# A change to a kernel

A Trainium2 kernel in raw Bass. Each change is traced through the code before it is run; then its result is given, and at the end why.

## The inputs

From the reference program:

~~~python
D_MODEL = 1024
BATCH = 1
SEQ = 512
DEPTH = 1
CONV_WIDTH = 512
CONV_KERNEL = 31
N_HEADS = 8
HEAD_K = 64
HEAD_V = 64
KEY_DIM = N_HEADS * HEAD_K
VAL_DIM = N_HEADS * HEAD_V
SHORT_CONV = 4
CHUNK = 64
N_GROUPS = 4
EXPERTS_PER_GROUP = 8
N_EXPERTS = N_GROUPS * EXPERTS_PER_GROUP
TOP_K = 2
D_EXPERT = 256
EPS = 1e-6
IN_SPLITS = (2 * CONV_WIDTH, KEY_DIM, KEY_DIM, VAL_DIM, VAL_DIM, N_HEADS, N_HEADS, D_MODEL, D_MODEL)
D_IN = 2 * CONV_WIDTH + 2 * KEY_DIM + 2 * VAL_DIM + 2 * N_HEADS + 2 * D_MODEL
kernel_name = 'hybrid_conformer_gdn_hiermoe'
_drawn_inputs = setup_inputs
def setup_inputs(seed: int = 0) -> dict:
    key = jax.random.key(seed)
    ks = jax.random.split(key, 24)
    L = DEPTH
    def nrm(k, shape, scale):
        return jax.random.normal(k, shape, dtype=jnp.float32) * scale
    def gain(k, shape):
        return 1.0 + 0.01 * jax.random.normal(k, shape, dtype=jnp.float32)
    dt = jnp.exp(jax.random.uniform(ks[12], (L, N_HEADS), minval=np.log(1e-3), maxval=np.log(1e-1)))
    return {
        'x': nrm(ks[0], (BATCH, SEQ, D_MODEL), 1.0),
        'norm_mix_gain': gain(ks[1], (L, D_MODEL)),
        'w_in': nrm(ks[2], (L, D_MODEL, D_IN), D_MODEL ** -0.5),
        'conv_dw_w': nrm(ks[3], (L, CONV_KERNEL, CONV_WIDTH), CONV_KERNEL ** -0.5),
        'conv_dw_b': nrm(ks[4], (L, CONV_WIDTH), 0.01),
        'conv_ln_gain': gain(ks[5], (L, CONV_WIDTH)),
        'conv_ln_bias': nrm(ks[6], (L, CONV_WIDTH), 0.01),
        'w_conv_out': nrm(ks[7], (L, CONV_WIDTH, D_MODEL), CONV_WIDTH ** -0.5),
        'gdn_conv_w': nrm(ks[8], (L, SHORT_CONV, 2 * KEY_DIM + VAL_DIM), SHORT_CONV ** -0.5),
        'gdn_a_log': jnp.log(jax.random.uniform(ks[9], (L, N_HEADS), minval=1.0, maxval=16.0)),
        'gdn_dt_bias': jnp.log(jnp.expm1(dt)),
        'gdn_norm_gain': gain(ks[10], (L, HEAD_V)),
        'w_gdn_out': nrm(ks[11], (L, VAL_DIM, D_MODEL), VAL_DIM ** -0.5),
        'w_out': nrm(ks[13], (L, D_MODEL, D_MODEL), D_MODEL ** -0.5),
        'norm_ffn_gain': gain(ks[14], (L, D_MODEL)),
        'w_router_group': nrm(ks[15], (L, D_MODEL, N_GROUPS), D_MODEL ** -0.5),
        'b_router_group': nrm(ks[16], (L, N_GROUPS), 0.01),
        'w_router_expert': nrm(ks[17], (L, D_MODEL, N_EXPERTS), D_MODEL ** -0.5),
        'b_router_expert': nrm(ks[18], (L, N_EXPERTS), 0.01),
        'w_expert_gate': nrm(ks[19], (L, N_EXPERTS, D_MODEL, D_EXPERT), D_MODEL ** -0.5),
        'w_expert_up': nrm(ks[20], (L, N_EXPERTS, D_MODEL, D_EXPERT), D_MODEL ** -0.5),
        'w_expert_down': nrm(ks[21], (L, N_EXPERTS, D_EXPERT, D_MODEL), D_EXPERT ** -0.5),
        'final_norm_gain': gain(ks[22], (D_MODEL,)),
    }
def setup_inputs(seed=0):
    import zlib
    import numpy as np
    out = dict(_drawn_inputs(seed))
    spreads = {}
    factors = {'norm_mix_gain': 3.958,
     'conv_dw_b': 3.702,
     'conv_ln_gain': 5.928,
     'conv_ln_bias': 6.505,
     'gdn_norm_gain': 3.866,
     'norm_ffn_gain': 3.301,
     'b_router_group': 5.264,
     'b_router_expert': 3.43,
     'final_norm_gain': 5.655}
    for name, (base, spread) in spreads.items():
        noise = np.random.default_rng([zlib.crc32(name.encode()), seed]).standard_normal(out[name].shape)
        drawn = base * np.exp(spread * noise) if base else spread * noise
        out[name] = __import__('jax').numpy.asarray(drawn.astype(out[name].dtype))
    for name, factor in factors.items():
        out[name] = (out[name] * factor).astype(out[name].dtype)
    return out
~~~

## The kernel

This version passes the check below. Parts that the changes do not touch are left out, as marked.

~~~python
from contextlib import ExitStack
import concourse.bass as bass
from concourse import mybir
F32 = mybir.dt.float32
FR = mybir.dt.float32r
I32 = mybir.dt.int32
ACT = mybir.ActivationFunctionType
ALU = mybir.AluOpType
AX = mybir.AxisListType
P = 128
EPS = 1e-6
NEG = -1e30
# ... lines 13 to 19 left out
    def tell(self, ins, name, by=1):
# ... lines 21 to 23 left out
def hybrid_layer(nc, a, out, h2_rows, y_rows, h2T_keep, CAP):
    _, T, D = a["x"].shape
    KT = D // P
    NT = T // P
# ... lines 28 to 31 left out
    VD = a["w_gdn_out"].shape[1]
# ... lines 33 to 35 left out
    NG = a["w_router_group"].shape[2]
    NE = a["w_router_expert"].shape[2]
    EG = NE // NG
    DE = a["w_expert_gate"].shape[3]
    JE = DE // P
# ... lines 41 to 47 left out
    REST = CAP - NARROW
# ... lines 49 to 52 left out
    EXTRA = NE
# ... lines 54 to 59 left out
    NR = NG + NE
# ... lines 61 to 66 left out
    with ExitStack() as ctx:
        S = Signals(nc, ctx)
        tell = S.tell
        def wait(eng, name, n):
            if not isinstance(n, int) or n > 0:
                eng.wait_ge(S[name], n)
# ... lines 73 to 78 left out
        def take(n):
            top[0] += n
            assert top[0] <= ARENA, top[0]
            return top[0] - n
        def at(off, *shape):
            n = 1
            for s in shape:
                n *= s
            v = arena[:, off:off + n]
            if len(shape) == 1:
                return v
            names = "abcd"[:len(shape)]
            return v.rearrange(f"p ({' '.join(names)}) -> p {' '.join(names)}", **dict(zip(names[1:], shape[1:])))
# ... lines 92 to 100 left out
        R_ZG = take(NT * VD)
        assert top[0] - R_RING >= 6 * ESLOT
        R_UP = take(CF * (T + TAPS - 1))
        R_ACC = take(CF * T)
        R_TMP = take(4 * T)
        def parts(name, off, *shape, dt=FR):
            n = 1
            for d in shape:
                n *= d
            with ExitStack() as below:
                if off > 0:
                    below.enter_context(nc.sbuf_tensor(f"{name}_below", [P, off], F32))
                v = below.enter_context(nc.sbuf_tensor(name, [P, n], dt))[:, :]
            names = "abcd"[:len(shape)]
            return v.rearrange(f"p ({' '.join(names)}) -> p {' '.join(names)}", **dict(zip(names[1:], shape[1:])))
        h_hi = parts("h_hi", R_HT, KT, T)
        h_lo = parts("h_lo", R_SIG + KT * T, KT, T)
        WP = KT * P
        NSL = 4
        o_parts = [R_RING + 2 * WSLOT, R_RING + 2 * WSLOT + 2 * WP, R_U, R_U + 2 * WP]
        w_hi = [parts(f"w_hi{i}", o, WP) for i, o in enumerate(o_parts)]
        w_lo = [parts(f"w_lo{i}", o + WP, WP) for i, o in enumerate(o_parts)]
        u_hi, u_lo = parts("u_hi", R_UP, CF, T), parts("u_lo", R_ACC, CF, T)
        o_hi, o_lo = parts("o_hi", R_KDEC, NP, T), parts("o_lo", R_VTOK, NT, NP, P)
        BP = CF * P
        b_hi = [parts(f"b_hi{i}", R_QK + 2 * i * BP, CF, P) for i in range(2)]
        b_lo = [parts(f"b_lo{i}", R_QK + (2 * i + 1) * BP, CF, P) for i in range(2)]
        ab_hi = parts("ab_hi", R_ZG + D + T, KT, 2 * H)
        ab_lo = parts("ab_lo", R_ZG + D + T + KT * 2 * H, KT, 2 * H)
        y_hi, y_lo = ([parts(f"y{n}{i}", o + i * KT // 2 * T, KT // 2, T) for i in range(2)]
                      for n, o in (("hi", R_QKT), ("lo", R_SIG)))
        wo_hi = [[parts(f"wo{hf}_hi{i}", o, KT // 2, HALF) for i, o in enumerate(oo)]
                 for hf, oo in enumerate(((R_VTOK, R_KDEC), (R_QK + 2 * NP * T // 2, R_ZG)))]
        wo_lo = [[parts(f"wo{hf}_lo{i}", o + i * KT // 2 * HALF, KT // 2, HALF) for i in range(2)]
# ... lines 135 to 140 stand in the diff
        dwstage = at(R_KDEC, CW)
        gcstage = at(R_VTOK, 3 * VD)
        abT = at(R_ZG + D, T)
        vT = at(R_SIG + NP * T, NP, T)
        MT = at(R_SIG, H, NT, P)
        Tm = at(R_UP, GRP, NT, P)
        Xm = at(R_TMP, GRP, NT, P)
        pick = at(R_U + GRP * T, SB - 1, P)
        sig = [at(R_SIG, KT, T), at(R_QKT, KT, T)]
        yT = sig[0]
        kT = at(R_QK, NP, T)
        qT = at(R_QK + NP * T, NP, T)
        vtok = at(R_VTOK, NT, VD)
        kdec = at(R_KDEC, NT, VD)
        qkT = at(R_QKT, H, NT, P)
        cacc = [at(R_QKT + i * T, T) for i in range(3)]
        U = at(R_U, H, NT, P)
        zgT = at(R_ZG, NP, T)
        NSTG = 2
        stage = [at(R_ZG + i * T, T) for i in range(NSTG)]
# ... lines 161 to 165 left out
        dec = [at(R_TMP + (2 + i) * T, NT, P) for i in range(2)]
        sq = [at(R_TMP + i * T, T) for i in range(2)]
        sgl = [at(R_TMP + (2 + i) * T, T) for i in range(2)]
        rbuf, vn, o_t, o_s = (at(R_TMP + i * T, T) for i in range(4))
        lsq = [at(R_ZG + (NSTG + i) * T, T) for i in range(2)]
# ... lines 171 to 173 left out
        triu_s = at(take(P), P)
        tril_s = at(take(P), P)
        ones = at(take(P), P)
# ... lines 177 to 184 left out
        assert R_REC + HG * SB <= R_MASK + 7 * P + 24 - HG * SB
# ... lines 186 to 209 left out
        wd = [at(o + 2 * EPART, JE, D) for o in slot_at]
        assert slot_at[-1] + ESLOT <= R_ZG and EPART == JE * D
        R_Y = R_ZG
        ysb = [at(R_Y + i * D, D) for i in range(2)]
        R_S2 = R_RING + 2 * WSLOT
        assert R_Y + 2 * D <= R_UP
# ... lines 216 to 220 left out
        o2 = R_S2 + 2 * D + KT * NR + NL - NR
        assert o2 + D <= R_RING + 3 * WSLOT
        R_HE = (R_UP + 3 * D, R_MASK)
        heT_x = at(R_MASK + D, KT, REST)
        heT = [at(o, KT, CAP) for o in R_HE]
        heT_p = [at(o, KT, 2 * NARROW) for o in R_HE]
        NHS = 3
        hs = [at(R_UP + i * D, D) for i in range(NHS)]
        h2T = at(R_RING + WSLOT, KT, T)
        h2T_all = at(slot_at[5], KT, T)
        h2 = at(R_UP, NT, D)
        rt = R_TMP
        NRT = NT * NE
        def rte(i):
            return at(rt + i * NRT, NT, NE)
        lg = at(rt + 10 * NRT, NT, NR)
        le, oh1, oh2, pos, Mx, cov, rtmp, desc, rtmp2 = (rte(i) for i in range(9))
# ... lines 238 to 245 stand in the diff
        tie_col, e_col, half_col, key_col, rank = (at(R_SORT + 6 * NE + i, 1) for i in range(5))
        rows_r = at(R_SORT + 6 * NE + 5, 2, NE)
        rows_e = at(R_SORT + 8 * NE + 5, 2, CAP)
        both_e = at(R_SORT + 8 * NE + 5 + 2 * CAP, 2, 2, NARROW)
        assert R_SORT + 8 * NE + 5 + 2 * CAP + 4 * NARROW <= R_Y + 2 * D
        ridx = at(R_UP + NT * D, 2, NE)
        assert NT * D + 2 * NE <= CF * (2 * T + TAPS - 1)
        ohg = at(rt + 10 * NRT + NT * NR, NT, NG)
        dg = at(rt + 10 * NRT + NT * NR + NT * NG, NT, NG)
        rbias = at(rt + 10 * NRT + NT * NR + 2 * NT * NG, NR)
        descg = at(rt + 10 * NRT + NT * NR + 2 * NT * NG + NR, NT, NG)
        ovf = at(rt + 10 * NRT + NT * NR + 3 * NT * NG + NR, 2)
        e0 = rt + 10 * NRT + NT * NR + 3 * NT * NG + NR + 2
        assert e0 == R_E0 and o2 == R_O2 and 2 * DE <= 5 * NRT
        hidT = at(R_E0, JE, CAP)
        hidT_n = at(R_E0, JE, NARROW)
# ... lines 262 to 267 stand in the diff
        ohid = at(R_UP, JE, T)
        zero = at(R_ZG, D)
        gath = [at(R_EXP + 2 * c * D, 2, D) for c in range(NT)]
        bank = [ctx.enter_context(nc.psum_tensor(f"bank{i}", [P, 512], F32))[:, :] for i in range(8)]
        steps = list(range(NFIX)) + [EXTRA] + list(range(NFIX, NE))
        NSTEP = len(steps)
        step_of = {s: i for i, s in enumerate(steps)}
        def outs(i):
            return i + 1 + sum(s in BROAD for s in steps[:i + 1])
        def rows_of(s):
            return CAP if s in WIDE else REST if s == EXTRA else NARROW
        def slot_of(s):
            return HOME[step_of[s] % NSLOT]
        def nth_load(s):
            return step_of[s] // NSLOT + 1
        groups = [(0, 1), (2, 3), (4, 5), (EXTRA,)]
        XG = 3
        col_of = {s: HOME[s] for s in range(NFIX)}
        col_of[EXTRA] = NFIX // 2
        idx_col = {g: HOME[groups[g][0]] - NFIX // 2 for g in range(XG)}
        idx_col[XG] = NFIX // 2
        for s in range(NFIX, NE):
            if s in WIDE:
                col_of[s] = idx_col[len(groups)] = NFIX + WIDE.index(s)
                groups.append((s,))
            elif groups[-1][0] in BROAD or len(groups[-1]) == 2:
                col_of[s] = idx_col[len(groups)] = NW + sum(g[0] >= NFIX and len(g) == 2 for g in groups)
                groups.append((s,))
            else:
                col_of[s] = col_of[s - 1] + NPAIR
                groups[-1] += (s,)
        group_of = {s: g for g, members in enumerate(groups) for s in members}
        assert sorted(col_of[s] for s in range(NE) if s >= NFIX) == list(range(NFIX, NE))
        ring_of = {g: g - (g > XG) for g in range(len(groups)) if g != XG}
        in_ring = {r: g for g, r in ring_of.items()}
        def size_of(g):
            return sum(rows_of(s) for s in groups[g])
# ... lines 305 to 354 left out
        def _(pe):
# ... lines 356 to 402 left out
            def proj_half(half, chunk, f, name, freed_by, fam):
                s = cidx[chunk] * NPC + f
                if half == 0:
# ... lines 406 to 410 left out
                for k in range(half * KT // 2, (half + 1) * KT // 2):
                    ins = split_product(b[:], (wh[:, k, :], wl[:, k, :]), (h_hi[:, k, :], h_lo[:, k, :]), k == 0,
                                        k == KT - 1)
                if half == 1:
# ... lines 415 to 443 left out
            ins = pe.matmul(b[:, SC:2 * SC], ones, gt.rearrange("p a b -> p (a b)"), start=True, stop=True)
# ... lines 445 to 456 left out
            def gate_half(half, g, m):
                proj_half(half, f"g{'cd'[g]}{m // NP}", m % NP, ("gate", g, m), ("gate_ready", (1 - g) * KT + m + 1),
# ... lines 459 to 462 left out
            def zg_half(half, f):
                proj_half(half, "zg", f, ("zg", f), ("zg_silu", f + 1), "zg_mm")
# ... lines 465 to 640 left out
            halves = [(half, m) for m in range(KT) for half in range(2)]
            def scan_gate():
                half, m = halves.pop(0)
                gate_half(half, 0, m)
# ... lines 645 to 715 left out
            def copied(c, half):
                if (c, half) == (NT - 2, 0):
                    return "h2_ready", NT
                return "h2T_ready", 2 * c + half + (c < NT - 2)
            def h2_tile(c):
                for half in range(2):
                    b = begin(("h2T", c, half), copied(c, half))
                    wait(pe, *normed(c))
                    for k in range(4):
                        ins = pe.transpose(b[:, k * P:(k + 1) * P],
                                           h2[:, c, :].rearrange("p (q k) -> p k q", k=KT)[:, 4 * half + k, :], ident)
                    end(ins, ("h2T", c, half), "route_mm")
            def logits_tile(c):
# ... lines 729 to 734 left out
                for k in range(KT):
                    if k % KH == 0:
                        wait(pe, *copied(c, k // KH))
# ... lines 738 to 741 left out
                for c in range(NT):
                    b = begin(("wo", c, hf), ("x1_ready", p * NT + c + 1))
                    for m in range(KT):
                        if c == 0:
                            wait(pe, "w_lo_v", NPC + 4 * p + m // 2 + 1)
                        if c == 0 and p == 0:
                            wait(pe, "br_lo", CF + m + 1)
                        i, k = divmod(m, KT // 2)
                        ins = split_product(b[:], [y[i][:, k, c * P:(c + 1) * P] for y in (y_hi, y_lo)],
                                            [w[hf][i][:, k, :] for w in (wo_hi, wo_lo)], m == 0, m == KT - 1)
                    end(ins, ("wo", c, hf), "wo_mm")
                    if p == 1 and c > 0:
                        h2_tile(c - 1)
                    if p == 1 and c > 1:
                        logits_tile(c - 2)
            logits_tile(NT - 2)
            h2_tile(NT - 1)
# ... lines 759 to 769 stand in the diff
                pe.matmul(b[:, 0:NE], ones, Mx[:, c, :], start=(c == 0), stop=(c == NT - 1))
            for c in range(NT):
                ins = pe.matmul(b[0:NE, NE:NE + 1], Mx[:, c, :], ones[:, 0:1], start=(c == 0), stop=(c == NT - 1))
            end(ins, "count", "route_mm")
# ... lines 774 to 780 stand in the diff
            end(ins, "rows", "route_mm")
            b = begin("order", ("sorted", 2), 5)
            wait(pe, "perm_ready", 2)
            pe.matmul(b[0:1, 0:NE], e_col[0:NE, :], perm[0:NE, :], start=True, stop=True)
            ins = pe.matmul(b[:, NE:2 * NE], ones[0:NE, :], on_diag[0:NE, :], start=True, stop=True)
            end(ins, "order", "route_mm")
            b = begin("rows_e", ("perm_ready", 5), 6)
            wait(pe, "perm_ready", 3)
            for q in range(2):
                ins = pe.transpose(b[0:NE, q * CAP:(q + 1) * CAP], rows_r[0:CAP, q, :], ident[0:CAP, 0:CAP])
            end(ins, "rows_e", "route_mm")
            b = begin("sorted", ("sorted", 8), 7)
            wait(pe, "perm_ready", 5)
            for q in range(2):
                pe.matmul(b[0:REST, 4 * NE + q:4 * NE + q + 1], rows_e[0:NE, q, NARROW:CAP], perm[0:NE, 0:1], start=True,
                          stop=True)
            for q in range(2):
                pe.matmul(b[:, q * NE:(q + 1) * NE], both_e[0:NE, q, :, :].rearrange("p a b -> p (a b)"), perm[0:NE, :],
                          start=True, stop=True)
            for q in range(2):
                ins = pe.matmul(b[0:CAP, (2 + q) * NE:(3 + q) * NE], rows_e[0:NE, q, :], perm[0:NE, :], start=True,
                                stop=True)
            end(ins, "sorted", "route_mm")
            for b in range(5):
                wait(pe, *used[b])
# ... lines 806 to 820 stand in the diff
                n = rows_of(s)
# ... lines 822 to 827 stand in the diff
                        continue
                    for t in range(2):
                        ins = pe.matmul(o[t * NARROW:(t + 1) * NARROW, 0:DE],
                                        heT_p[ring_of[g] % 2][:, k, lo:lo + NARROW], w[:, 1 - t, k, :],
                                        start=(k == 0), stop=(k == KT - 1))
                ins.then_inc(S["ex_gu"], 1)
            def ex_ht(i):
                n = rows_of(steps[i])
                wait(pe, "ex_hid", i + 1)
                wait(pe, "hidT", i)
                for m in range(JE):
                    ins = pe.transpose(bank[4][:, m * n:(m + 1) * n],
                                       hid[0:n, :].rearrange("p (q m) -> p m q", m=JE)[:, m, :], ident[0:n, 0:n])
                ins.then_inc(S["ex_ht"], 1)
            def ex_dn(i):
                s = steps[i]
                wait(pe, "hidT", i + 1)
                wait(pe, f"ld_d{slot_of(s)}", 16 * nth_load(s))
                if s in BROAD or (i > 0 and steps[i - 1] in BROAD):
                    wait(pe, "ex_y", outs(i - 1))
                elif i > 1:
                    wait(pe, "ex_y", outs(i - 2))
                n, w = rows_of(s), wd[slot_of(s)]
                if s in BROAD:
                    for hf in range(NH2):
                        for m in range(JE):
                            ins = pe.matmul(bank[6 + hf][0:n, :], (hidT_x if s == EXTRA else hidT)[:, m, :],
                                            w[:, m, hf * HALF:(hf + 1) * HALF], start=(m == 0), stop=(m == JE - 1))
                        ins.then_inc(S["ex_d"], 1)
                else:
                    for m in range(JE):
                        for hf in range(NH2):
                            ins = pe.matmul(bank[6 + i % 2][hf * NARROW:(hf + 1) * NARROW, :], hidT_n[:, m, :],
                                            w[:, m, hf * HALF:(hf + 1) * HALF], start=(m == 0), stop=(m == JE - 1))
                    ins.then_inc(S["ex_d"], 1)
            ex_tr(0)
# ... lines 864 to 870 stand in the diff
                    wait(pe, *used[7])
                if i == 1:
                    b = begin("flag", ("flag_ready", 1), 5)
                    wait(pe, "route_dif", 3)
                    ins = pe.matmul(b[0:1, 0:1], ones[:, 0:1], ovf[:, 0:1], start=True, stop=True)
                    end(ins, "flag", "route_mm")
                if i > 0:
                    ex_dn(i - 1)
                ex_ht(i)
            ex_dn(NSTEP - 1)
            wait(pe, "flag_ready", 1)
            wait(pe, "ex_y", outs(NSTEP - 1))
            fv = pe.value_load(flag_i[0:1, 0:1], min_val=0, max_val=2 * T)
            with pe.If(fv > 0):
                wait(pe, "ov_h2", 16)
                for k in range(KT):
                    for c in range(NT):
                        ins = pe.transpose(bank[k][:, c * P:(c + 1) * P],
# ... lines 889 to 891 left out
                with pe.Fori(0, NE) as e:
                    wait(pe, "ov_ld", 48 * e + 48)
                    for m in range(JE):
                        pe.wait_ge(S["ov_hid"], e * JE + m + 1)
# ... lines 896 to 900 left out
                    for c in range(NT):
                        for hf in range(NH2):
                            if c == 0 and hf == 0:
                                pe.wait_ge(S["ov_hid"], e * JE + JE + 1)
                            pe.wait_ge(S["ov_acc"], e * 2 * NT + c * NH2 + hf + 1)
                            for m in range(JE):
                                ins = pe.matmul(bank[2][:], ohid[:, m, c * P:(c + 1) * P],
                                                wd[2][:, m, hf * HALF:(hf + 1) * HALF], start=(m == 0),
                                                stop=(m == JE - 1))
# ... lines 910 to 915 left out
        def _(sp):
# ... lines 917 to 976 left out
            wde = a["w_expert_down"][0].rearrange("e (p m) n -> e p m n", m=JE)
            def expert_gu(s, e, parts=(0, 1)):
                j = slot_of(s)
                for i in parts:
# ... lines 981 to 1047 left out
        def _(gp):
# ... lines 1049 to 1056 left out
            link(gp.memset(ones, 1.0))
            link(sel(head_of[:, 0:1], ones[:, 0:1], [[0, 1]], DK - 1, -1))
            link(sel(head_of[:, 1:2], ones[:, 0:1], [[0, 1]], -DK, 1))
            gp.memset(mean_w, 1.0 / CW).then_inc(S["consts"], 1)
            sel(ident, ones, [[1, P]], 0, -1, ALU.is_equal).then_inc(S["consts"], 1)
            sel(triu, ones, [[1, P]], 0, -1).then_inc(S["consts"], 1)
            sel(triu_s, ones, [[1, P]], -1, -1).then_inc(S["consts"], 1)
            sel(tril_s, ones, [[-1, P]], -1, 1).then_inc(S["consts"], 1)
            link(gp.memset(at(R_MASK, 7 * P + 24), 0.0))
            pm = pair_m.rearrange("p (b s) -> p b s", s=2 * SB)
            link(sel(pm, ones.rearrange("p (b s) -> p b s", s=2 * SB), [[-2 * SB, P // (2 * SB)], [0, 2 * SB]], 0, 1))
            link(sel(pm, pm, [[2 * SB, P // (2 * SB)], [0, 2 * SB]], SB - 1, -1))
            link(gp.memset(pm[:, :, 0:SB], 0.0))
            link(sel(blk, ones[:, 0:NB], [[-SB, NB]], 0, 1))
# ... lines 1071 to 1143 left out
            gp.iota(rank_row, [[1, CAP]], 0, 0, allow_small_or_imprecise_dtypes=True).then_inc(S["rconst"], 1)
            gp.iota(code_c[:, 0, :, :], [[0, 2], [P, NT]], 1, 1, allow_small_or_imprecise_dtypes=True)\
                .then_inc(S["rconst"], 1)
            gp.iota(code_c[:, 1, :, :], [[T, 2], [P, NT]], 1, 1, allow_small_or_imprecise_dtypes=True)\
                .then_inc(S["rconst"], 1)
            wait(gp, "wo_mm", NT)
            first = 1 << 20
            link(gp.memset(half_col, -1.0))
            sel(half_col, half_col, [[0, 1]], -HP, 1, fill=-2.0).then_inc(S["rconst"], 1)
            gp.iota(e_col, [[0, 1]], 0, 1, allow_small_or_imprecise_dtypes=True).then_inc(S["rconst"], 1)
            link(gp.iota(tie_row, [[-1, NE]], NE - 1, 0, allow_small_or_imprecise_dtypes=True))
            gp.iota(tie_row[:, 0:NFIX], [[-1, NFIX]], first, 0, allow_small_or_imprecise_dtypes=True)\
                .then_inc(S["rconst"], 1)
            link(gp.iota(tie_col, [[0, 1]], NE - 1, -1, allow_small_or_imprecise_dtypes=True))
            link(gp.iota(rank, [[0, 1]], first, -1, allow_small_or_imprecise_dtypes=True))
            link(sel(tie_col, tie_col, [[0, 1]], -NFIX, 1))
            link(sel(rank, rank, [[0, 1]], NFIX - 1, -1))
            gp.tensor_tensor(tie_col, tie_col, rank, ALU.add).then_inc(S["rconst"], 1)
            gp.wait_ge(S["idx_ready"], 2)
            gp.wait_ge(S["st_h2"], 16 * NT)
            gp.wait_ge(S["zeroed"], 16 * NZ)
# ... lines 1165 to 1171 stand in the diff
                    wait(gp, "sorted", 7)
                col = idx_col[g]
                gp.indirect_dma_start(out=hs[g % NHS][0:n, :], out_offset=None, in_=h2_rows,
                                      in_offset=bass.IndirectOffsetOnAxis(ap=row_idx[0:n, 0, col:col + 1], axis=0),
                                      bounds_check=T - 1, oob_is_err=False).then_inc(S[f"ld_h{g % NHS}"], 16)
            y_half = y_rows.rearrange("r (h n) -> (r h) n", h=NH2)
            def scatter(i):
                s = steps[i]
                gp.wait_ge(S["ex_y"], outs(i))
                if i == 0:
                    wait(gp, "sorted", 8)
                col, n = col_of[s], rows_of(s)
                if s in BROAD:
                    gp.indirect_dma_start(out=y_rows, in_=ysb[i % 2][0:n, :], in_offset=None,
                                          out_offset=bass.IndirectOffsetOnAxis(ap=row_idx[0:n, 1, col:col + 1], axis=0),
                                          bounds_check=2 * T - 1, oob_is_err=False).then_inc(S[f"st_y{i % 2}"], 16)
                else:
                    gp.indirect_dma_start(out=y_half, in_=ysb[i % 2][:, 0:HALF], in_offset=None,
                                          out_offset=bass.IndirectOffsetOnAxis(ap=row_half[:, col:col + 1], axis=0),
                                          bounds_check=2 * NH2 * T - 1, oob_is_err=False).then_inc(S[f"st_y{i % 2}"], 16)
            for g in range(NHS):
                gather(g)
            for i, s in enumerate(steps):
                g = group_of[s]
                if s == groups[g][0] and g + NHS < len(groups):
                    gather(g + NHS)
# ... lines 1198 to 1201 left out
        def _(act):
# ... lines 1203 to 1479 left out
            def h2T_copy(c):
                for half in range(1 if c == NT - 2 else 0, 2):
                    tell(act.activation(h2T[:, 4 * half:4 * half + 4, c * P:(c + 1) * P],
                                        ready(act, ("h2T", c, half)).rearrange("p (k n) -> p k n", k=4), ACT.Copy),
                         "h2T_ready")
            for c in range(NT):
                act.wait_ge(S["x1_ready"], NT + c + 1)
                if c > 0:
                    act.wait_ge(S["ss"], NT + c)
                act.activation(junk, x1[:, c, :], ACT.Square, accum_out=sm["ss2"][:, c:c + 1]).then_inc(S["ss"], 1)
                act.wait_ge(S["ss"], NT + c + 1)
                act.activation(sm["ss2"][:, c:c + 1], sm["ss2"][:, c:c + 1], ACT.Sqrt, scale=1.0 / D,
                               bias=epsb).then_inc(S["rms"], 1)
                if c > 0:
                    h2T_copy(c - 1)
            h2T_copy(NT - 1)
            act.wait_ge(S["route_dif"], 1)
            act.activation(dg, dg, ACT.Exp).then_inc(S["route_exp"], 1)
# ... lines 1498 to 1509 stand in the diff
            def ex_silu(i):
                wait(act, "ex_gu", i + 1)
                wait(act, "ex_hid", i)
                o, n = bank[2 + i % 2], rows_of(steps[i])
                if steps[i] in BROAD:
                    ins = act.activation(sil[0:n, :], o[0:n, 0:DE], ACT.Silu)
                else:
                    ins = act.activation(sil[0:n, :], o[NARROW:NARROW + n, 0:DE], ACT.Silu)
                ins.then_inc(S["ex_sil"], 1)
            def hidT_copy(i):
                s = steps[i]
                wait(act, "ex_ht", i + 1)
                wait(act, "ex_d", outs(i - 1))
                dst = hidT if s in WIDE else hidT_x if s == EXTRA else hidT_n
                act.activation(dst, bank[4][:, 0:JE * rows_of(s)].rearrange("p (m n) -> p m n", m=JE), ACT.Copy)\
                    .then_inc(S["hidT"], 1)
            def ex_y(i):
                wait(act, f"st_y{i % 2}", 16 * (i // 2))
                n = rows_of(steps[i])
                if steps[i] in BROAD:
                    for hf in range(NH2):
                        wait(act, "ex_d", outs(i - 1) + hf + 1)
                        act.activation(ysb[i % 2][0:n, hf * HALF:(hf + 1) * HALF], bank[6 + hf][0:n, :], ACT.Copy)\
                            .then_inc(S["ex_y"], 1)
                else:
                    wait(act, "ex_d", outs(i))
                    act.activation(ysb[i % 2][:, 0:HALF], bank[6 + i % 2][:], ACT.Copy).then_inc(S["ex_y"], 1)
            heT_copy(0)
            act.wait_ge(S["route_dif"], 3)
            act.wait_ge(S["sorted"], 9)
# ... lines 1540 to 1546 stand in the diff
                hidT_copy(i)
            ex_y(NSTEP - 1)
            act.wait_ge(S["flag_ready"], 1)
            fv = act.value_load(flag_i[0:1, 0:1], min_val=0, max_val=2 * T)
            with act.If(fv > 0):
                for k in range(KT):
                    act.wait_ge(S["h2T_again"], k + 1)
                    act.activation(h2T_all[:, k, :], bank[k][:], ACT.Copy).then_inc(S["h2T_ready"], 1)
                with act.Fori(0, NE) as e:
                    for m in range(JE):
                        act.wait_ge(S["ex_gu"], 2 * (e * JE + m) + NSTEP + 1)
                        act.wait_ge(S["ov_hid"], e * JE + m + 1)
                        act.activation(osil, bank[0][:], ACT.Silu).then_inc(S["ex_sil"], 1)
            for c in range(NT):
                act.wait_ge(S["x2_ready"], c + 1)
                if c > 0:
                    act.wait_ge(S["ss"], 2 * NT + c)
                act.activation(at(R_UP, D), x1[:, c, :], ACT.Square, accum_out=sm["ss3"][:, c:c + 1]).then_inc(S["ss"], 1)
# ... lines 1565 to 1568 left out
        def _(v):
# ... lines 1570 to 1597 left out
            def dw(n):
                for _ in range(n):
# ... lines 1600 to 1605 left out
                    if t == 0:
                        if i >= 2:
                            v.wait_ge(S["dw_done"], i - 1)
                        ins = TS(into, upad[:, i, 0:T], par[:, o:o + 1], par[:, o + TAPS:o + TAPS + 1], ALU.mult,
                                 ALU.add)
                    else:
                        v.wait_ge(S["dw_step"], n_tap[0] - 1 if t < TAPS - 1 else n_tap[0])
                        ins = STT(out=into, in0=upad[:, i, t:t + T], scalar=par[:, o + t:o + t + 1],
                                  in1=prev, op0=ALU.mult, op1=ALU.add)
# ... lines 1615 to 1619 left out
            def conv(f):
# ... lines 1621 to 1627 left out
                for t in range(1, ST):
                    ins = STT(out=y[:, t:], in0=src[:, 0:T - t], scalar=par[:, w0 + ST - 1 - t:w0 + ST - t], in1=y[:, t:],
                              op0=ALU.mult, op1=ALU.add)
# ... lines 1631 to 1649 left out
            tell(TT(y_sp, absb[:, :, H:2 * H], bc(dtb.unsqueeze(1), [P, NT, H]), ALU.add), "y_sp")
# ... lines 1651 to 1653 left out
            link(TT(sp_b, sp_b, sp_a, ALU.add))
# ... lines 1655 to 1686 left out
            link(v.tensor_reduce(eye_c, ident.rearrange("p (b s) -> p s b", s=SB), AX.X, ALU.add))
# ... lines 1688 to 1696 left out
            def own_blocks(grp):
# ... lines 1698 to 1700 left out
                for b in range(NB):
# ... lines 1702 to 1704 left out
                    else:
                        ins = STT(out=own_acc if b < NB - 1 else own[0], in0=blk_b, scalar=blk[:, b:b + 1], in1=own_acc,
                                  op0=ALU.mult, op1=ALU.add)
# ... lines 1708 to 1781 left out
            for c in range(NT):
# ... lines 1783 to 1797 left out
                if c < NT - 1:
# ... lines 1799 to 1801 left out
                    for r in range(2):
                        rs = slice(DK * r, DK * r + DK)
                        dst = Sst[rs, :, DK * r:DK * r + DK]
                        if c > 0:
                            link(TT(dst, dst, bc(gls[rs, c, :].unsqueeze(2), [DK, NP, DK]), ALU.mult))
                            tell(TT(dst, dst, src[rs, :, DK * r:DK * r + DK], ALU.add), "S_ready")
# ... lines 1808 to 1811 left out
                if c > 0:
                    v.wait_ge(S["st_ready"], 2 * c)
                    tell(TT(o_t, o_t, src[:], ALU.add), "ov_read")
# ... lines 1815 to 1823 left out
                v.tensor_reduce(oss[:, c, :], heads(o_s), AX.X, ALU.add).then_inc(S["oss"], 1)
                if c > 0:
                    gated(c - 1)
            def wo_low(hf, q):
                v.wait_ge(S["w_hi"], LAST_PIECE + 1 + 4 * (1 - hf) + q + 1)
                ks = slice(2 * q, 2 * q + 2)
                half = slice(2 * (q % 2), 2 * (q % 2) + 2)
                TT(wo_lo[hf][q // 2][:, half, :], at(place[cidx[f"wo{hf}"]], KT, HALF)[:, ks, :],
                   wo_hi[hf][q // 2][:, half, :].bitcast(F32), ALU.subtract)\
# ... lines 1833 to 1851 left out
            for m_ in range(KT):
# ... lines 1853 to 1855 left out
                TT(yT[:, m_, :], yT[:, m_, :], sig[1][:, m_, :], ALU.add).then_inc(S["y_ready"], 1)
# ... lines 1857 to 1860 left out
                wo_low(0, q)
            v.wait_ge(S["ld_part2"], 48)
            v.wait_ge(S["yc_mm"], KT)
            def add_half(c, hf):
                src = ready(v, ("wo", c, hf))
                xx = x1[:, c, hf * HALF:(hf + 1) * HALF]
                tell(TT(xx, xx, src[:], ALU.add), "x1_ready")
            for c in range(NT):
                v.wait_ge(S[f"ld_x{c}"], 32)
                add_half(c, 1)
            for c in range(NT):
                add_half(c, 0)
                if c == NT - 1:
                    src = ready(v, ("h2T", NT - 2, 0))
                    v.tensor_copy(h2T[:, 0:KH, (NT - 2) * P:(NT - 1) * P], src.rearrange("p (k n) -> p k n", k=KH))\
                        .then_inc(S["h2_ready"], 1)
                v.wait_ge(S["rms"], c + 1)
                link(v.reciprocal(sm["r2"][:, c:c + 1], sm["ss2"][:, c:c + 1]))
# ... lines 1879 to 1884 stand in the diff
            tell(TT(lg, src[:, 0:NT * NL].rearrange("p (c n) -> p c n", c=NT)[:, :, 0:NR], bc(rbias.unsqueeze(1), [P, NT, NR]),
                    ALU.add), "routed")
            v.wait_ge(S["routed"], 1)
            def col(s, n):
                return bc(sm[s].unsqueeze(2), [P, NT, n])
            def first_max(dst, x, n, dsc, mx):
                link(v.tensor_reduce(sm[mx], x, AX.X, ALU.max))
                link(TT(dst, x, col(mx, n), ALU.is_equal))
                link(TT(dst, dst, dsc, ALU.mult))
                link(v.tensor_reduce(sm["ix"], dst, AX.X, ALU.max))
                link(TT(dst, dst, col("ix", n), ALU.is_equal))
            glog, elog = lg[:, :, 0:NG], lg[:, :, NG:NR]
            first_max(ohg, glog, NG, descg, "gm")
            TT(dg, glog, col("gm", NG), ALU.subtract).then_inc(S["route_dif"], 1)
            link(TS(ohg, ohg, -NEG, NEG, ALU.mult, ALU.add))
            link(TT(le.rearrange("p c (g e) -> p c g e", g=NG), elog.rearrange("p c (g e) -> p c g e", g=NG),
                    bc(ohg.unsqueeze(3), [P, NT, NG, EG]), ALU.add))
# ... lines 1902 to 1908 stand in the diff
                        .then_inc(S["codes"], 1)
            TT(sm["tt"], sm["m2"], sm["m1"], ALU.subtract).then_inc(S["route_dif"], 1)
            v.wait_ge(S["route_exp"], 1)
            link(v.tensor_reduce(sm["gs"], dg, AX.X, ALU.add))
            v.wait_ge(S["route_exp"], 2)
            link(TS(sm["gp"], sm["tt"], 1.0, None, ALU.add))
            link(TT(sm["gp"], sm["gp"], sm["gs"], ALU.mult))
            link(v.reciprocal(sm["w1"], sm["gp"]))
            link(TT(sm["w2"], sm["w1"], sm["tt"], ALU.mult))
# ... lines 1918 to 1924 stand in the diff
                link(TT(tmp, oh, pos, ALU.mult))
                link(v.tensor_reduce(sm[pr], tmp, AX.X, ALU.add))
                for c in range(NT):
                    ins = TS(row_of[:, r, c, :], rank_row, sm[pr][:, c:c + 1], None, ALU.is_equal)
                    if c == NT - 1:
                        ins.then_inc(S["M_onehot"], 1)
                    else:
                        link(ins)
            src = ready(v, "count")
            link(STT(out=key_row[0:NE, :], in0=src[0:NE, 0:NE], scalar=float(NE), in1=tie_row[0:NE, :], op0=ALU.mult,
                     op1=ALU.add))
            STT(out=key_col[0:NE, :], in0=src[0:NE, NE:NE + 1], scalar=float(NE), in1=tie_col[0:NE, :], op0=ALU.mult,
                op1=ALU.add).then_inc(S["keys"], 1)
            v.wait_ge(S["keys"], 1)
            link(TS(above[0:NE, :], key_row[0:NE, :], key_col[0:NE, :], None, ALU.is_gt))
            link(v.tensor_reduce(rank[0:NE, :], above[0:NE, :], AX.X, ALU.add))
            TS(perm[0:NE, :], rank_row[0:NE, 0:NE], rank[0:NE, :], None, ALU.is_equal).then_inc(S["perm_ready"], 1)
            TS(on_diag[0:NE, :], ident[0:NE, 0:NE], rank[0:NE, :], None, ALU.mult).then_inc(S["perm_ready"], 1)
            def row_index(codes_of, tmp):
                link(TS(tmp, codes_of, 0.0, NO_ROW, ALU.is_equal, ALU.mult))
                link(STT(out=tmp, in0=codes_of, scalar=-1.0, in1=tmp, op0=ALU.add, op1=ALU.add))
            def half_index(codes_of, tmp):
                link(TS(tmp, codes_of, 0.0, NO_ROW, ALU.is_equal, ALU.mult))
                link(STT(out=tmp, in0=codes_of, scalar=2.0, in1=tmp, op0=ALU.mult, op1=ALU.add))
            low, high, NF2 = slice(0, NARROW), slice(NARROW, P), NFIX // 2
            src = ready(v, "rows")
            o = src[0:CAP, 0:2 * NE].rearrange("p (a b) -> p a b", a=2)
# ... lines 1952 to 1954 left out
            v.tensor_copy(rows_r[0:CAP, :, :], o).then_inc(S["perm_ready"], 1)
# ... lines 1956 to 1959 left out
            o = src[0:NE, 0:2 * CAP].rearrange("p (a b) -> p a b", a=2)
# ... lines 1961 to 1966 left out
            link(TS(tmp, tmp, half_col, None, ALU.add))
# ... lines 1968 to 1972 left out
            o = src[0:CAP, 2 * NE:4 * NE].rearrange("p (a b) -> p a b", a=2)[:, :, NFIX:NW]
            tmp = ridx[0:CAP, :, NFIX + 1:NW + 1]
            row_index(o, tmp)
            v.tensor_copy(row_idx[0:CAP, :, NFIX:NW], tmp).then_inc(S["sorted"], 1)
# ... lines 1977 to 1983 left out
            link(TS(tmp, tmp, half_col, None, ALU.add))
# ... lines 1985 to 1987 left out
            for limit, op, by in ((float(NFIX), ALU.is_lt, -rest), (0.0, ALU.is_equal, rest)):
                link(TS(above, rank_of, limit, by, op, ALU.mult))
                v.wait_ge(S["sorted"], 9)
                link(TT(wide_row, wide_row, above, ALU.add))
            for r, oh in enumerate((oh1, oh2)):
                tmp = (rtmp, rtmp2)[r]
                link(TT(tmp, oh, bc(wide_row.unsqueeze(1), [P, NT, NE]), ALU.mult))
                link(v.tensor_reduce(sm["mx"], tmp, AX.X, ALU.add))
                ins = STT(out=sm[f"v{r + 1}"], in0=sm[f"p{r + 1}"], scalar=-float(NARROW), in1=sm["mx"], op0=ALU.add,
                          op1=ALU.is_lt)
                link(ins) if r == 0 else ins.then_inc(S["codes"], 1)
            link(v.tensor_copy(ovf[:, 1:2], ones[:, 0:1]))
            v.wait_ge(S["codes"], 5)
            for r, (oh, w) in enumerate(((oh1, "w1"), (oh2, "w2"))):
# ... lines 2002 to 2007 left out
                else:
                    link(TT(rtmp, oh, col("ix", NE), ALU.mult))
                    link(TT(cov, cov, rtmp, ALU.add))
            link(TT(sm["mx"], sm["v1"], sm["v2"], ALU.add))
            link(TS(sm["mx"], sm["mx"], -1.0, 2.0, ALU.mult, ALU.add))
            v.tensor_reduce(ovf[:, 0:1], sm["mx"], AX.X, ALU.add).then_inc(S["route_dif"], 1)
# ... lines 2014 to 2026 left out
            with v.If(fv > 0):
# ... lines 2028 to 2033 left out
                with v.Fori(0, NE) as e:
                    for m in range(JE):
                        v.wait_ge(S["ex_gu"], 2 * (e * JE + m) + NSTEP + 2)
                        v.wait_ge(S["ex_sil"], e * JE + m + NSTEP + 1)
                        TT(ohid[:, m, :], osil, bank[1][:], ALU.mult).then_inc(S["ov_hid"], 1)
                    for c in range(NT):
                        for hf in range(NH2):
                            v.wait_ge(S["ex_d"], e * 2 * NT + c * NH2 + hf + outs(NSTEP - 1) + 1)
                            xx = x1[:, c, hf * HALF:(hf + 1) * HALF]
                            ins = STT(out=xx, in0=bank[2][:], scalar=cov[:, c, 0:1], in1=xx, op0=ALU.mult, op1=ALU.add)
# ... lines 2044 to 2056 left out
            for c in range(NT):
                v.wait_ge(S[f"ld_x{c}"], 48)
                for r in range(2):
                    ins = STT(out=x1[:, c, :], in0=gath[c][:, r, :], scalar=sm[f"w{r + 1}"][:, c:c + 1], in1=x1[:, c, :],
                              op0=ALU.mult, op1=ALU.add)
# ... lines 2062 to 2072 left out
CAP = 96
def kernel(**inputs):
# ... lines 2075 to 2088 left out
    hybrid_layer(nc, args, out, h2_rows, y_rows, h2T_keep, CAP)
    r = run_bass_kernel_spmd(nc, [arrays], core_ids=[0])
    return r.results[0]["out_0_dram"]
~~~

## The check

Each version is built for the chip and then run in the instruction-level simulator with its race detector on. The run must end, and the outputs must be finite and agree with the reference within bounds. A version can fail by a data race, a semaphore race, a deadlock, NaN or inf, wrong values, a read of memory that it has not written, or a refusal by the build. The simulator fills memory that was never written with NaN and refuses most reads of bytes that still belong to an earlier tile.

## Change 1, to the kernel above

~~~diff
--- before.py
+++ after.py
@@ -135,6 +135,11 @@
                  for hf, o in enumerate((R_RING, R_U))]
         R_O2 = R_RING + 2 * WSLOT + 2 * D + KT * NR + 64 - NR
         R_E0 = R_TMP + 10 * NT * NE + NT * NR + 3 * NT * NG + NR + 2
+        R_ONE = R_E0 + JE * CAP
+        ones_r, triu_r = parts("ones_r", R_ONE, P), parts("triu_r", R_ONE + P, P)
+        Mx_r = parts("Mx_r", R_TMP + 4 * NT * NE, NT, NE)
+        row_of = parts("row_of", R_ZG, 2, NT, CAP)
+        codes = parts("codes", R_ZG + 2 * NT * CAP, 2, NT, 2, NE)
         arena = ctx.enter_context(nc.sbuf_tensor("arena", [P, ARENA], F32))
         x1 = at(R_HT, NT, D)
         xs = at(R_SIG, NT, D)
@@ -238,8 +243,6 @@
         rank_row = at(rt + 9 * NRT, CAP)
         code_c = at(rt + 9 * NRT + CAP, 2, 2, NT)
         assert CAP + 4 * NT <= NRT
-        row_of = at(R_Y, 2, NT, CAP)
-        codes = at(R_Y + 2 * NT * CAP, 2, NT, 2, NE)
         R_SORT = R_Y + 2 * NT * CAP + 4 * NRT
         tie_row, key_row, above, perm, on_diag, wide_row = (at(R_SORT + i * NE, NE) for i in range(6))
         rank_of = key_row
@@ -262,6 +265,8 @@
         hidT_x = at(R_E0, JE, REST)
         sil, hid = at(rt, DE), at(rt + DE, DE)
         assert e0 + JE * CAP <= rt + 4 * T, (e0 + JE * CAP - rt)
+        assert e0 + JE * CAP == R_ONE
+        assert e0 + JE * CAP + 2 * P <= rt + 4 * T
         KH = KT // 2
         osil = at(slot_at[1], T)
         h2f = at(slot_at[4], NT, D)
@@ -759,11 +764,11 @@
             logits_tile(NT - 1)
             held.clear()
             b = begin("rank", ("routed", 2))
-            wait(pe, "M_onehot", 1)
-            hot = Mx.rearrange("p c n -> p (c n)")
-            pe.matmul(b[:, 0:NT * NE], triu_s, hot, start=True, stop=False)
+            wait(pe, "M_onehot", 2)
+            hot = Mx_r.rearrange("p c n -> p (c n)")
+            pe.matmul(b[:, 0:NT * NE], triu_r, hot, start=True, stop=False)
             for d in range(1, NT):
-                ins = pe.matmul(b[:, d * NE:NT * NE], ones, hot[:, 0:(NT - d) * NE], start=False, stop=(d == NT - 1))
+                ins = pe.matmul(b[:, d * NE:NT * NE], ones_r, hot[:, 0:(NT - d) * NE], start=False, stop=(d == NT - 1))
             end(ins, "rank", "route_mm")
             b = begin("count", ("keys", 1), 5)
             for c in range(NT):
@@ -774,7 +779,7 @@
             b = begin("rows", ("perm_ready", 3), 4)
             for i in range(2 * NT):
                 if i % NT == 0:
-                    wait(pe, "M_onehot", 2 + i // NT)
+                    wait(pe, "M_onehot", 3 + i // NT)
                 ins = pe.matmul(b[0:CAP, 0:2 * NE], row_of[:, i // NT, i % NT, :],
                                 codes[:, i // NT, i % NT, :, :].rearrange("p q e -> p (q e)"), start=(i == 0),
                                 stop=(i == 2 * NT - 1))
@@ -806,15 +811,17 @@
             def ex_tr(g):
                 n = size_of(g)
                 wait(pe, f"ld_h{g % NHS}", 16 * (g // NHS + 1))
-                wait(pe, "heT", g)
+                wait(pe, "heT", g + (g > 0))
                 for k in range(KT):
                     ins = pe.transpose(bank[k // KH][:, (k % KH) * n:(k % KH + 1) * n],
                                        hs[g % NHS][0:n, :].rearrange("p (q k) -> p k q", k=KT)[:, k, :], ident[0:n, 0:n])
+                    if g == 0 and k == KH - 1:
+                        ins.then_inc(S["ex_tr"], 1)
                 ins.then_inc(S["ex_tr"], 1)
             def ex_gu(i):
                 s = steps[i]
                 g = group_of[s]
-                wait(pe, "heT", g + 1)
+                wait(pe, "heT", g + 2 if i > 0 else 1)
                 wait(pe, f"ld_g{slot_of(s)}", 32 * nth_load(s))
                 wait(pe, "ex_hid", i - 1)
                 o = bank[2 + i % 2]
@@ -822,6 +829,8 @@
                 w = wgu[slot_of(s)]
                 lo = NARROW * groups[g].index(s)
                 for k in range(KT):
+                    if i == 0 and k == KH:
+                        wait(pe, "heT", 2)
                     if s in BROAD:
                         x = heT_x if s == EXTRA else heT[ring_of[g] % 2]
                         ins = pe.matmul(o[0:n, :], x[:, k, :], w[:, :, k, :], start=(k == 0), stop=(k == KT - 1))
@@ -864,7 +873,7 @@
             for i, s in enumerate(steps):
                 g = group_of[s]
                 ex_gu(i)
-                if s == groups[g][0] and g + 1 < len(groups):
+                if s == groups[g][-1 if g == 0 else 0] and g + 1 < len(groups):
                     ex_tr(g + 1)
                 if i == 0:
                     wait(pe, *used[6])
@@ -1165,7 +1174,7 @@
             def gather(g):
                 n = size_of(g)
                 if g >= NHS:
-                    wait(gp, "ex_tr", g - NHS + 1)
+                    wait(gp, "ex_tr", g - NHS + 2)
                 if g == XG:
                     wait(gp, "sorted", 4)
                 if g == group_of[NFIX]:
@@ -1498,12 +1507,15 @@
             act.wait_ge(S["route_dif"], 2)
             act.activation(sm["tt"], sm["tt"], ACT.Exp).then_inc(S["route_exp"], 1)
             def heT_copy(g):
-                wait(act, "ex_tr", g + 1)
+                wait(act, "ex_tr", g + 2 if g > 0 else 1)
                 if g in ring_of and ring_of[g] >= 2:
                     wait(act, "ex_gu", step_of[groups[in_ring[ring_of[g] - 2]][-1]] + 1)
                 n = size_of(g)
                 dst = heT_x if g not in ring_of else (heT if n == CAP else heT_p)[ring_of[g] % 2]
                 for half in range(2):
+                    if g == 0 and half == 1:
+                        ins.then_inc(S["heT"], 1)
+                        wait(act, "ex_tr", 2)
                     ins = act.activation(dst[:, half * KH:(half + 1) * KH, :],
                                          bank[half][:, 0:KH * n].rearrange("p (k n) -> p k n", k=KH), ACT.Copy)
                 ins.then_inc(S["heT"], 1)
@@ -1540,7 +1552,7 @@
             for i, s in enumerate(steps):
                 g = group_of[s]
                 ex_silu(i)
-                if s == groups[g][0] and g + 1 < len(groups):
+                if s == groups[g][-1 if g == 0 else 0] and g + 1 < len(groups):
                     heT_copy(g + 1)
                 if i > 0:
                     ex_y(i - 1)
@@ -1879,6 +1891,8 @@
                 v.wait_ge(S["x1_ready"], NT + c + 1)
                 STT(out=h2[:, c, :], in0=x1[:, c, :], scalar=sm["r2"][:, c:c + 1], in1=gain2, op0=ALU.mult,
                     op1=ALU.mult).then_inc(S["h2_ready"], 1)
+            v.tensor_copy(ones_r, ones)
+            v.tensor_copy(triu_r, triu_s).then_inc(S["M_onehot"], 1)
             v.wait_ge(S["ld_rbias"], 32)
             v.wait_ge(S["rconst"], 10)
             src = ready(v, "logits")
@@ -1902,7 +1916,7 @@
             first_max(oh1, le, NE, desc, "m1")
             link(STT(out=rtmp, in0=oh1, scalar=4 * NEG, in1=le, op0=ALU.mult, op1=ALU.add))
             first_max(oh2, rtmp, NE, desc, "m2")
-            TT(Mx, oh1, oh2, ALU.add).then_inc(S["M_onehot"], 1)
+            TT(Mx_r, oh1, oh2, ALU.add).then_inc(S["M_onehot"], 1)
             for r, oh in enumerate((oh1, oh2)):
                 for q in range(2):
                     TT(codes[:, r, :, q, :], oh, bc(code_c[:, q, r, :].unsqueeze(2), [P, NT, NE]), ALU.mult)\
@@ -1918,7 +1932,7 @@
             src = ready(v, "rank")
             tell(v.tensor_copy(pos.rearrange("p a b -> p (a b)"), src[:, 0:NT * NE]), "routed")
             v.wait_ge(S["routed"], 2)
-            v.wait_ge(S["M_onehot"], 1)
+            v.wait_ge(S["M_onehot"], 2)
             v.wait_ge(S["codes"], 4)
             for r, oh in enumerate((oh1, oh2)):
                 tmp, pr = (rtmp, rtmp2)[r], f"p{r + 1}"
~~~

### Trace

1. The hunks, in order.
- Line 135: new float32r tensors `ones_r`, `triu_r` (at `R_ONE`), `Mx_r` (at `R_TMP + 4*NT*NE`); `row_of` and `codes` become float32r `parts` at `R_ZG`.
- Line 238: the F32 arena views `row_of`, `codes` go.
- Line 262: two asserts on `R_ONE`.
- Line 759: the "rank" matmuls read `triu_r`, `ones_r`, `Mx_r`; `M_onehot` wait 1 to 2.
- Line 774: "rows" wait becomes `3 + i // NT`.
- Lines 806, 822: `ex_tr(0)` increments `ex_tr` twice; `heT` waits shift; banks 0, 1.
- Line 864: `ex_tr(1)` moves from step 0 to step 1.
- Line 1165: the gather's `ex_tr` wait rises by 1.
- Lines 1498, 1540: `heT_copy(0)` increments `heT` twice; `heT_copy(1)` moves to step 1.
- Line 1879: two DVE copies into `ones_r`, `triu_r`; one more `M_onehot` increment.
- Line 1902: the sum of one-hots is written to `Mx_r` in place of `Mx`.
- Line 1918: DVE wait on `M_onehot` 1 to 2.

2. Numbers. T=512, D=1024, KT=8, KH=4, NT=4, NE=32, NG=4, NR=36, NRT=128, JE=2, CAP=96. `R_E0 - R_TMP` = 1280 + 144 + 48 + 36 + 2 = 1510. `R_ONE - R_TMP` = 1510 + 192 = 1702, plus 2·128 = 1958 ≤ 4·T = 2048. Both asserts hold. `row_of` has 768 elements, `codes` 512; `R_SORT = R_Y + 768 + 512` starts just after them, and `R_Y = R_ZG`, so the offsets are unchanged. `Mx_r` at `R_TMP + 512` coincides with `Mx = rte(4)`. No space is added, since `parts` frees its tensors and aliases the arena.

3. `M_onehot`. The DVE increments: 1 on the `triu_r` copy, 2 on `TT(Mx_r, ...)`, 3 and 4 on the last `TS(row_of[:, r, c, :], ...)` for r=0, 1. PE waits 2 for "rank", 3 at i=0 and 4 at i=4 for "rows"; DVE waits 2. All increments come from one engine, whose queue is strict FIFO by the Trainium skill, PSUM page. Can two increments meet one value in another order? The increments 1 and 2 are separated by the `link` chains of `first_max`, 2 and 3 by `v.wait_ge(S["M_onehot"], 2)`, 3 and 4 by links. The counts agree.

4. The copy into `ones_r` carries no increment. Is it complete when PE reads it? PE waits for value 2, posted by an instruction that follows many linked DVE instructions issued after the copy. The body of `link` is left out. The bytes of `ones_r` and `triu_r` lie in the fourth T-block of `R_TMP` (`o_s`, `sgl[1]`, `dec[1]` and the end of `Xm`). Their earlier users belong to the scan and gate phases or come before them, and the copies come after DVE has waited on `yc_mm` and, in `add_half`, on the "wo" banks, downstream of those phases. `descg`, `ovf` and `hidT` end at 1702, so nothing live overlaps.

5. Operand legality in "rank" and "rows". `pe.matmul(b[:, 0:128], triu_r, hot)` has both operands float32r; outputs of 128, 96, 64, 32 fp32 columns stay in one bank, with `start=True` on the first only. "rows" has `row_of` [128, 96] and `codes` [128, 64], both float32r, output `b[0:96, 0:64]`. Every one of these operands is written by a DVE instruction under its float32r name: `tensor_copy(ones_r, ...)`, `tensor_copy(triu_r, ...)`, `TT(Mx_r, ...)`, `TT(codes[...])`, `TS(row_of[...])`. The codes are integers up to 1 + 512 + 384 + 127 = 1024; how many mantissa bits float32r keeps, the Trainium skill does not say, and 1024 needs at most ten.

6. Who writes `Mx`? The "count" matmuls are unchanged: `pe.matmul(b[:, 0:NE], ones, Mx[:, c, :], ...)` and `pe.matmul(b[0:NE, NE:NE + 1], Mx[:, c, :], ones[:, 0:1], ...)`. The only printed writer, `TT(Mx, oh1, oh2, ALU.add)`, now writes `Mx_r`. `Mx` is a view of tensor `arena`; `Mx_r` is a separate tensor over the same 512 bytes per partition. On the chip the bytes are the one-hot sums, and PE's order is sound: "count" follows `wait(pe, "M_onehot", 2)`. The question is whether the last writer under another tensor name counts as another tile's data.

7. The kernel's own habit at such a point: `wo_low` reads the high part as `wo_hi[hf][q // 2][:, half, :].bitcast(F32)`, that is, through the tensor that was written, and not through an arena view. In "count" the read goes through `arena`, whose last write to `R_TMP+512..640` was earlier scan data (`vn`, `sq[1]`), overwritten since under the name `Mx_r`. The check refuses most reads of bytes that belong to another tile; here the bytes at the time of the read belong to `Mx_r`, and `Mx` has no write after it. This read happens on every schedule, at c=0 of "count". No printed line closes it.

8. The reverse aliases. `sil = at(rt, 256)` and `hid = at(rt+256, 256)` end at 512, clear of `Mx_r`. `ysb[i]` at `R_Y` covers `row_of` and `codes`; `ex_y` writes it before the scatter reads it. For a narrow step `ysb[i % 2][:, 0:HALF]` is written and read over the same range. `zero = at(R_ZG, D)` is read earlier by DMA; the lines that order it against `codes` are left out, and the addresses did not move.

9. `ex_tr` and `heT`. After `ex_tr(0)`: 1 at k=3, 2 at k=7; after `ex_tr(g)`: g+2. `heT_copy(0)` waits 1, copies bank 0, increments `heT`, waits 2, copies bank 1; ACT reads bank 0 while PE writes bank 1, different banks. `heT` after group g is g+2. `ex_tr(g)` waits `g + 1` for g>0, the full copy of group g−1: banks 0 and 1 are free. `gather(g)` waits `g - 3 + 2`, the end of `ex_tr(g-3)`: g=3 waits 2. `ex_gu(0)` waits `heT` 1 for k=0..3 and 2 at k=4; `ex_gu(1)` (g=0) waits 2; `ex_gu(2)` (g=1) waits 3.

10. A cycle? PE: `ex_gu(0)`, `ex_ht(0)` (needs `ex_hid` 1, from `ex_silu(0)`), `ex_gu(1)`, `ex_tr(1)` (needs `heT` 2, `ld_h1`), `ex_dn(0)` (needs `hidT` 1). ACT: `ex_silu(0)`, `hidT_copy(0)`, `ex_silu(1)`, `heT_copy(1)` (needs `ex_tr` 3, issued before `ex_dn(0)`), `ex_y(0)`. Step 2: `ex_gu(2)` needs `heT` 3, given; `ex_tr(2)` follows; `heT_copy(2)` waits `ex_gu` 2, past. GpSimd's `gather(3)` needs only `ex_tr` 2. Later groups keep the old order with shifted counts, and each wait is met by an earlier instruction.

11. Weighing. The semaphore shifts are consistent in steps 3, 9 and 10, and the float32r operands have writers under their names. The one open point is steps 6 and 7: "count" reads `Mx` through `arena` while the bytes were last written as `Mx_r`. It precedes "rows" and the expert loop and does not depend on timing. A refusal at build over float32r operands is possible but shown by no printed line; a pass is possible if the alias is followed by address alone. The forecast is a refused read of another tensor's bytes at the first "count" matmul.

Verdict before the run: it reads memory that it has not written, or goes out of bounds (chance of passing: 42 in 100).

### Result

The version read memory that it had not written, or went out of bounds.

~~~text
RuntimeError: Attempt to read data for sbuf tensor arena (id: 83) accessed memory that's potentially conflicting with
  - Mx_r (line 113, 
~~~

## Trying a fix

Steps 6 and 7 found this fault. In the message, id 83 belongs to `arena`, the tensor behind `Mx`; line 113, after which the text is cut, belongs to `Mx_r`. Both "count" matmuls need the written tensor's name, viewed as F32 beside `ones`.

~~~diff
--- before.py
+++ after.py
@@ -773,7 +773,8 @@
             b = begin("count", ("keys", 1), 5)
             for c in range(NT):
-                pe.matmul(b[:, 0:NE], ones, Mx[:, c, :], start=(c == 0), stop=(c == NT - 1))
+                pe.matmul(b[:, 0:NE], ones, Mx_r[:, c, :].bitcast(F32), start=(c == 0), stop=(c == NT - 1))
             for c in range(NT):
-                ins = pe.matmul(b[0:NE, NE:NE + 1], Mx[:, c, :], ones[:, 0:1], start=(c == 0), stop=(c == NT - 1))
+                ins = pe.matmul(b[0:NE, NE:NE + 1], Mx_r[:, c, :].bitcast(F32), ones[:, 0:1], start=(c == 0),
+                                stop=(c == NT - 1))
             end(ins, "count", "route_mm")
             b = begin("rows", ("perm_ready", 3), 4)
~~~

Both reads now go through the tensor that `TT(Mx_r, oh1, oh2, ALU.add)` wrote, after the wait for `M_onehot` 2. Zeros and ones are exact, and both operands stay F32. No count or space changes. The stopped run may have hidden a fault in "rows" or in the new `ex_tr` and `heT` order, and a left-out line may read `Mx`; the counts recheck well, so a pass is likely. Chance of passing: 86 in 100.

The patched version passed the check.

The run confirms that reads through `Mx_r` clear the refusal and that no fault was hidden behind it for this check to find. The patch only quiets the check: the "count" matmuls read the same bytes as F32, in the same order, as before. It gives up no overlap and no part of the change; no other printed place needs mending. The patched version was not run on a chip.

## Why change 1 failed

After a write under `Mx_r`, the check refuses a read of the same bytes through `arena`; the rule comes from the message. Before the change the two "count" lines were protected because the write also went through `Mx`. By the code only the checker objects: the addresses coincide and "count" follows `wait(pe, "M_onehot", 2)` on the PE queue; the failing version on a chip is not run.

The trace in hindsight. The forecast was right. Steps 6 and 7 decided it. Step 10 is false in two places: `gather(3)` does not need only `ex_tr` 2, since `g == XG` adds `wait(gp, "sorted", 4)`, and `ex_silu(0)` increments `ex_sil`, not `ex_hid`, whose increment in the expert loop is in left-out lines; the patched version keeps both. Step 7 guessed "earlier scan data (`vn`, `sq[1]`)" as the last `arena` write; `Xm` also lies at `R_TMP` and those writers are left out. Step 4 rested on the left-out `link`, step 8 on left-out waits. The result settles the alias doubt of step 11, and the patched version shows that the build accepts the float32r operands and that the check accepts the shifted counts.

To carry over. When a change redirects a write to a new tensor that aliases an arena view, list every remaining reader of the old view and check that each reads under the name last written.
